# A change to a kernel

A Trainium2 kernel in Tile. Each change is traced through the code before it is run; then its result is given, and at the end why.

## The inputs

From the reference program:

~~~python
D_MODEL = 1024
BATCH = 1
SEQ = 1024
DEPTH = 1
D_MIX = D_MODEL
MLA_HEADS = 4
MLA_NOPE = 128
MLA_ROPE = 64
MLA_QK = MLA_NOPE + MLA_ROPE
MLA_V = 128
MLA_Q_LORA = 384
MLA_KV_LORA = 256
DIFF_HEADS = 4
DIFF_DQK = 64
DIFF_DV = 2 * DIFF_DQK
IN_MLA = MLA_Q_LORA + MLA_KV_LORA + MLA_ROPE
IN_DIFF_Q = DIFF_HEADS * 2 * DIFF_DQK
IN_DIFF_V = DIFF_HEADS * DIFF_DV
IN_COLS = IN_MLA + 2 * IN_DIFF_Q + IN_DIFF_V
ROPE_THETA = 10000.0
Q_BLOCK = 128
RMS_EPS = 1e-6
PEER_HEADS = 8
PEER_NKEYS = 128
PEER_EXPERTS = PEER_NKEYS * PEER_NKEYS
PEER_DK_HALF = 128
PEER_TOPK = 16
PEER_CHUNK = 128
ADA_INIT = 0.2
kernel_name = "hybrid_mla_diffattn_peer_adaln"
_drawn_inputs = setup_inputs
def setup_inputs(seed: int = 0) -> dict:
    key = jax.random.key(seed)
    keys = iter(jax.random.split(key, 40))
    def nrm(shape, scale):
        return jax.random.normal(next(keys), shape, jnp.float32) * scale
    def gain(shape):
        return 1.0 + nrm(shape, 0.02)
    L = DEPTH
    return {
        'x': nrm((BATCH, SEQ, D_MODEL), 1.0),
        'c': nrm((BATCH, D_MODEL), 1.0),
        'ada_w': nrm((L, D_MODEL, 6 * D_MODEL), ADA_INIT * D_MODEL ** -0.5),
        'ada_b': nrm((L, 6 * D_MODEL), 0.02),
        'norm1_g': gain((L, D_MODEL)),
        'w_in': nrm((L, D_MODEL, IN_COLS), D_MODEL ** -0.5),
        'mla_q_lat_g': gain((L, MLA_Q_LORA)),
        'mla_w_q_up': nrm((L, MLA_Q_LORA, MLA_HEADS * MLA_QK), MLA_Q_LORA ** -0.5),
        'mla_kv_lat_g': gain((L, MLA_KV_LORA)),
        'mla_w_kv_up': nrm((L, MLA_KV_LORA, MLA_HEADS * (MLA_NOPE + MLA_V)), MLA_KV_LORA ** -0.5),
        'mla_q_g': gain((L, MLA_QK)),
        'mla_k_g': gain((L, MLA_QK)),
        'diff_q_g': gain((L, DIFF_DQK)),
        'diff_k_g': gain((L, DIFF_DQK)),
        'diff_lq1': nrm((L, DIFF_DQK), 0.1),
        'diff_lk1': nrm((L, DIFF_DQK), 0.1),
        'diff_lq2': nrm((L, DIFF_DQK), 0.1),
        'diff_lk2': nrm((L, DIFF_DQK), 0.1),
        'diff_subln_g': gain((L, DIFF_DV)),
        'w_out': nrm((L, D_MIX, D_MODEL), D_MIX ** -0.5),
        'norm2_g': gain((L, D_MODEL)),
        'peer_w_q': nrm((L, D_MODEL, PEER_HEADS * 2 * PEER_DK_HALF), D_MODEL ** -0.5),
        'peer_sub_keys': nrm((L, PEER_HEADS, 2, PEER_NKEYS, PEER_DK_HALF), PEER_DK_HALF ** -0.5),
        'peer_u': nrm((L, PEER_EXPERTS, D_MODEL), D_MODEL ** -0.5),
        'peer_v': nrm((L, PEER_EXPERTS, D_MODEL), PEER_HEADS ** -0.5),
    }
def setup_inputs(seed=0):
    import zlib
    import numpy as np
    out = dict(_drawn_inputs(seed))
    spreads = {}
    factors = {'ada_b': 3.459,
     'norm1_g': 8.0,
     'mla_q_lat_g': 8.0,
     'mla_w_q_up': 6.224,
     'mla_kv_lat_g': 8.0,
     'mla_w_kv_up': 3.774,
     'mla_q_g': 8.0,
     'mla_k_g': 8.0,
     'diff_q_g': 8.0,
     'diff_k_g': 8.0,
     'diff_lq1': 64.0,
     'diff_lk1': 8.0,
     'diff_lq2': 8.0,
     'diff_lk2': 4.58,
     'diff_subln_g': 59.139,
     'norm2_g': 8.0,
     'peer_u': 2.927}
    for name, (base, spread) in spreads.items():
        noise = np.random.default_rng([zlib.crc32(name.encode()), seed]).standard_normal(out[name].shape)
        drawn = base * np.exp(spread * noise) if base else spread * noise
        out[name] = __import__('jax').numpy.asarray(drawn.astype(out[name].dtype))
    for name, factor in factors.items():
        out[name] = (out[name] * factor).astype(out[name].dtype)
    return out
~~~

## The kernel

This version passes the check below. Parts that the changes do not touch are left out, as marked.

~~~python
import math
from contextlib import ExitStack
import numpy as np
import concourse.bass as bass
import concourse.tile as tile
from concourse import mybir
from concourse._compat import with_exitstack
from concourse.masks import make_identity
FT = mybir.dt.float32
FR = mybir.dt.float32r
I32 = mybir.dt.int32
U32 = mybir.dt.uint32
# ... lines 13 to 16 left out
PSUM = bass.MemoryType.PSUM
DRAM = bass.MemoryType.DRAM
D = 1024
# ... lines 20 to 27 stand in the diff
DIFF_SCALE = 64 ** -0.5
LAMBDA_INIT = 0.8 - 0.6 * math.exp(-0.3 * 0)
RB = 32
# ... lines 31 to 45 stand in the diff
        waiting = set()
        moved = False
        for st in sorted(live, key=lambda x: x[2]):
            try:
                c = next(st[0])
            except StopIteration:
                live.remove(st)
                moved = True
                break
            if c is not None:
                st[2] += c / st[1]
                yield c
                moved = True
                break
            waiting.add(id(st))
        if not moved:
            raise RuntimeError("streams wait for each other")
        front = [x[2] for x in live if id(x) not in waiting]
        for st in live:
            if id(st) in waiting and front:
                st[2] = max(st[2], min(front))
def run(g):
    for _ in g:
        pass
@with_exitstack
def decoder_layer(ctx: ExitStack, tc: tile.TileContext, a, out):
    nc = tc.nc
    const = ctx.enter_context(tc.tile_pool(name="const", bufs=1, side="left"))
    trunk = ExitStack()
    tconst = trunk.enter_context(tc.tile_pool(name="tconst", bufs=1, reuse_waits="tile", side="right"))
# ... lines 76 to 87 stand in the diff
    init = ExitStack()
# ... lines 89 to 96 stand in the diff
        return tp.tile([P, 4, P], FT, name="tp")
    def dtile(name, shape):
        return dram.tile(shape, FT, name=name)
    modd = dtile("modd", [6, D])
    x1d = dtile("x1d", [NT, P, D])
    h2d = dtile("h2d", [NT, P, D])
    h2td = dtile("h2td", [P, 2, 8, TOK])
# ... lines 104 to 108 left out
    vmd, vdd = (dtile(n, [NT, P, 512]) for n in ("vmd", "vdd"))
    gd = dtile("gd", [P, P // NJ, TOK // GB, NJ, GB])
# ... lines 111 to 135 left out
    def rows(ap, offset, n, dst, eng=None):
# ... lines 137 to 141 left out
    def ada(g, wp):
        bt = wp.tile([P, 512], FT, name="abias", bufs=1)
# ... lines 144 to 147 left out
        ps = bank()
# ... lines 149 to 212 left out
    def groups(ps, G, n, w, name):
        sq = w.tile([P, G, n], FT, name="sq", bufs=1)
        nc.scalar.activation(sq, ps, AF.Square)
        ss = small.tile([P, G], FT, name="ss_" + name)
        nc.vector.tensor_reduce(out=ss, in_=sq, axis=AX.X, op=OP.add)
# ... lines 218 to 220 left out
    def split(src, hi, lo, eng=None):
        nc.scalar.activation(hi, src, AF.Copy)
        (eng or nc.vector).tensor_sub(lo, src, hi.bitcast(FT))
    def split_scaled(src, g, hi, lo):
        nc.scalar.activation(hi, src, AF.Copy, scale=g)
        nc.vector.scalar_tensor_tensor(lo, src, g, hi.bitcast(FT), op0=OP.mult, op1=OP.subtract)
    def passes(out, ah, al, bh, bl, start, stop):
        nc.tensor.matmul(out, ah, bh, start=start, stop=False)
        nc.tensor.matmul(out, ah, bl, start=False, stop=False)
        nc.tensor.matmul(out, al, bh, start=False, stop=stop)
    def project(t0, n):
        ts = range(t0, t0 + n)
        with ExitStack() as c1:
# ... lines 234 to 236 left out
            wn = pool(c1, "wn", 2)
            wp = pool(c1, "wp", 9)
            w2 = pool(c1, "w2", 2)
            hH = hp.tile([P, 8, n * P], FR, name="hH")
            hL = hp.tile([P, 8, n * P], FR, name="hL")
            win = a["w_in"].rearrange("(k p) n -> k p n", p=P)
            def loadw(c0, m):
                hs, ls = [], []
                for k in range(8):
                    w = wr.tile([P, 512], FT, name="wraw")
                    nc.sync.dma_start(w[:, :m], win[k, :, c0:c0 + m])
                    h = wp.tile([P, 512], FR, name="wh")
                    l = wp.tile([P, 512], FR, name="wl")
                    split(w[:, :m], h[:, :m], l[:, :m])
                    hs.append(h)
                    ls.append(l)
# ... lines 253 to 259 stand in the diff
            loadx(t0 + 1)
            def load_up(name, K, m):
                w = [up.tile([P, 2304], FR, name=f"wup{i}")[:, :K * m].rearrange("p (k n) -> p k n", n=m)
# ... lines 263 to 278 left out
            def norm(t):
                if t not in xs:
                    loadx(t)
                xt = xs.pop(t)
                xn = wn.tile([P, D], FT, name="xn", bufs=1)
                ss = small.tile([P, 1], FT, name="ss1")
                nc.scalar.activation(xn, xt, AF.Square, accum_out=ss)
                r = rstd(ss, D, "n1")
                nc.vector.tensor_scalar(xn, xt, r, None, op0=OP.mult)
                for b in range(2):
# ... lines 289 to 291 left out
                    hf = wn.tile([P, 4, P], FT, name="hf")
# ... lines 293 to 300 left out
                    o = (slice(None), slice(4 * b, 4 * b + 4), slice((t - t0) * P, (t - t0 + 1) * P))
                    split(hf, hH[o], hL[o])
            def proj(w, m, t, ps):
                tt = slice((t - t0) * P, (t - t0 + 1) * P)
                for k in range(8):
                    passes(ps[:, :m], hH[:, k, tt], hL[:, k, tt], w[0][k][:, :m], w[1][k][:, :m], k == 0, k == 7)
            def normed(ps, n, name):
                sq = w2.tile([P, 512], FT, name="sq", bufs=1)
# ... lines 309 to 315 stand in the diff
                pt = tpt()
                h, l = (w2.tile([P, 3, P], FR, name=f"ql{i}") for i in range(2))
# ... lines 318 to 322 left out
            def up_proj(out, x, w, n, c0, c1):
                for k in range(n):
                    passes(out, x[0][:, k, :], x[1][:, k, :], w[0][:, k, c0:c1], w[1][:, k, c0:c1], k == 0, k == n - 1)
            def heads(ps, G, n, name):
                r = groups(ps, G, n, w2, name)
                y = w2.tile([P, G, n], FT, name="nat")
                nc.vector.tensor_mul(y, ps, r[:, :, None].to_broadcast([P, G, n]))
                return y
            def rope(y, tab, G):
                A = w2.tile([P, G, 64], FT, name="ropeA", bufs=1)
                B = w2.tile([P, G, 64], FT, name="ropeB", bufs=1)
                nc.vector.tensor_mul(A, y, tab[:, None, 0:64].to_broadcast([P, G, 64]))
                nc.vector.tensor_mul(B, y, tab[:, None, 64:128].to_broadcast([P, G, 64]))
                z = w2.tile([P, G, 64], FT, name="roped", bufs=1)
                nc.vector.tensor_sub(z[:, :, 0:32], A[:, :, 0:32], B[:, :, 32:64])
                nc.vector.tensor_add(z[:, :, 32:64], A[:, :, 32:64], B[:, :, 0:32])
                zz = w2.tile([P, G, P], FR, name="zz")
                nc.scalar.activation(zz[:, :, 0:64], z, AF.Copy)
                nc.vector.tensor_sub(zz[:, :, 64:128], z, zz[:, :, 0:64].bitcast(FT))
                return zz.bitcast(FT)
            def stage(src, dst, G, dt=FR):
                st = w2.tile([P, 4, P], dt, name="stage", bufs=3)
                nc.scalar.activation(st[:, :G, :], src, AF.Copy)
                nc.scalar.dma_start(dst, st[:, :G, :].bitcast(FT))
            def stage_split(src, dst, g):
                h = w2.tile([P, 4, P], FR, name="stage", bufs=3)
                l = w2.tile([P, 4, P], FR, name="stage", bufs=3)
# ... lines 350 to 352 left out
            def lagged(*stages):
                st = {}
                for k in range(t0, t0 + n + len(stages) - 1):
                    for i, (f, cost) in enumerate(stages):
                        if t0 <= k - i < t0 + n:
                            st[k - i] = f(k - i, slice((k - i) * P, (k - i + 1) * P), st.get(k - i))
                            yield cost
# ... lines 360 to 376 left out
            def lq1(t, tt, ql):
# ... lines 378 to 380 left out
                y = heads(pu.rearrange("p (g n) -> p g n", n=128), 4, 128, "qn")
                z = heads(pv[:, 0:256].rearrange("p (g n) -> p g n", n=64), 4, 64, "qp")
# ... lines 383 to 386 left out
            yield from lagged((lq0, 4.0), (lql, 0.5), (lq1, 3.0), (lq2, 1.0))
# ... lines 388 to 390 left out
            def lk0(t, tt, _):
                ps = bank()
                proj(wk, 320, t, ps)
                y = normed(ps, 256, "lk")
                z = heads(ps[:, 256:320].rearrange("p (g n) -> p g n", n=64), 1, 64, "kp")
# ... lines 396 to 400 left out
            def lk1(t, tt, kl):
                pu, pv = bank(), bank()
                up_proj(pu, kl, wkv_up, 2, 0, 512)
                up_proj(pv, kl, wkv_up, 2, 512, 1024)
                y = heads(pu.rearrange("p (g n) -> p g n", n=128), 4, 128, "kn")
# ... lines 406 to 410 left out
            yield from lagged((lk0, 3.0), (lkl, 0.5), (lk1, 3.0), (lk2, 0.5))
            wdk = loadw(1216, 512)
            def diff(w, tab, dst):
                def d0(t, tt, _):
                    ps = bank()
                    proj(w, 512, t, ps)
                    y = heads(ps.rearrange("p (g n) -> p g n", n=64), 8, 64, "d")
# ... lines 418 to 423 left out
            yield from diff(wdq, rope_table("diff_q_g"), dqd)
            wdv = loadw(1728, 512)
            yield from diff(wdk, rope_table("diff_k_g"), dkd)
            for t in ts:
                ps = bank()
                proj(wdv, 512, t, ps)
                stage(ps[:, :512].rearrange("p (g n) -> p g n", n=P),
                      vdd[t].rearrange("p (g n) -> p g n", n=P), 4, FT)
# ... lines 432 to 438 stand in the diff
            hdm = pool(c1, "hdm", 2)
            kp = pool(c1, "kp", 1)
            nk = t0 + n
            N = n * P
            hs = slice(t0 * P, nk * P)
            kpT = kp.tile([P, nk * P], FR, name="kpT")
            nc.sync.dma_start(kpT.bitcast(FT), kpd[:, :nk * P])
            def softmax(ps, L, l, name):
# ... lines 447 to 451 left out
                p = ap.tile([P, nk * P], FT, name=name, bufs=1 if name == "p2" else 2)
                ls = small.tile([P, 1], FT, name="ls") if len(ps) > 1 else None
                for i, (b, c, e) in enumerate(ps):
                    nc.scalar.activation(p[:, c:e], b[:, :e - c], AF.Exp, bias=nm[:, 0:1], accum_out=ls if i else l)
                if len(ps) > 1:
# ... lines 457 to 467 stand in the diff
                        o = b[:, c - c0:e - c0]
                        for j, (u, v) in enumerate(terms):
                            nc.tensor.matmul(o, u, v[:, c:e], start=(j == 0), stop=(e < L and j == len(terms) - 1))
                    if e0 == L:
# ... lines 472 to 478 stand in the diff
                    e = min(b + 4, m)
                    for k in range(b, e):
                        nc.tensor.transpose(pt[:, k - b, :], w[:, k * P:(k + 1) * P], ident)
                    nc.scalar.activation(pT[:, b:e, :], pt[:, :e - b, :], AF.Copy)
# ... lines 483 to 489 stand in the diff
                if vx is vmd:
                    nc.sync.dma_start(qf[:, 0:3], qx[:, h, :, hs])
# ... lines 492 to 496 left out
                        nc.sync.dma_start(qf[64 * r:64 * r + 64, 2:4], qx[64 - 64 * r:128 - 64 * r, h, :, hs])
                v = hdd.tile([P, nk, P], FT, name="hv" + z, bufs=1)
# ... lines 499 to 505 stand in the diff
                for i in range(e):
                    nc.tensor.transpose(pt[:, i, :], on[:, i, :], ident)
                o = (slice(None), h, slice(i0 * P, (i0 + e) * P))
                split_scaled(pt[:, :e].rearrange("p i n -> p (i n)"), g, mH[o], mL[o])
            def unit(kind, h, i, head):
                L = (t0 + i + 1) * P
                qs = slice(i * P, (i + 1) * P)
                o = i % 4
                if i == 0:
                    head["kvq"] = load(kd, vmd, qd, h, "m") if kind == "m" else load(dkd, vdd, dqd, h, "d")
                if o == 0:
                    head["l"] = small.tile([P, 2, 4], FT, name="l" + kind)
                l = head["l"]
                k, v, q = head["kvq"]
                if kind == "m":
                    ps = scores(((q[:, 0, qs], k[:, 0]), (q[:, 0, qs], k[:, 1]), (q[:, 1, qs], k[:, 0]),
                                 (q[:, 2, qs], kpT), (q[:, 3, qs], kpT)), L)
                    w = softmax(ps, L, l[:, 0, o:o + 1], "pm")
                    yield
                else:
                    ps = scores(((q[:, 0, qs], k[:, 0]), (q[:, 2, qs], k[:, 0])), L)
                    w = softmax(ps, L, l[:, 0, o:o + 1], "pd")
                    ps = scores(((q[:, 1, qs], k[:, 1]), (q[:, 3, qs], k[:, 1])), L)
                    p2 = softmax(ps, L, l[:, 1, o:o + 1], "p2")
# ... lines 530 to 532 left out
                    nc.vector.scalar_tensor_tensor(w[:, :L], p2[:, :L], f, w[:, :L], op0=OP.mult, op1=OP.add)
                    yield
                pT = turned(w, L)
                yield
                if o == 0:
                    head["od"] = bank("ov").rearrange("p (a b) -> p a b", b=P)
                od = head["od"]
                m = L // P
                for j in range(m):
                    nc.tensor.matmul(od[:, o], pT[:, j, :], v[:, j, :], start=(j == 0), stop=(j == m - 1))
# ... lines 543 to 545 left out
                r1 = small.tile([P, 4], FT, name="r1" + kind)
                nc.vector.reciprocal(r1[:, :e], l[:, 0, :e])
# ... lines 548 to 563 stand in the diff
                    live.append(unit(*units[step]))
                for u in list(reversed(live)):
                    if next(u, 0) == 0:
                        live.remove(u)
                yield 0.35 * (t0 + n / 2)
# ... lines 569 to 576 stand in the diff
            sh2r = rows(modd, 3 * D, D, wo.tile([P, D], FT, name="sh2r"), nc.sync)
            sc2r = rows(modd, 4 * D, D, wo.tile([P, D], FT, name="sc2r"), nc.sync)
            n2r = rows(a["norm2_g"], 0, D, w2.tile([P, D], FT, name="h2n"), nc.sync)
            nc.vector.tensor_scalar(sc2r, sc2r, 1.0, math.sqrt(D), op0=OP.add, op1=OP.mult)
            nc.vector.tensor_mul(sc2r, sc2r, n2r)
            x1 = [wo.tile([P, D], FT, name=f"x1_{i}") for i in range(n)]
            for i in range(n):
                nc.sync.dma_start(x1[i], xin[t0 + i])
            for c in range(2):
                cs = slice(c * 512, (c + 1) * 512)
                hl = []
                for k in range(8):
                    w = wp.tile([P, 512], FT, name="wraw", bufs=3)
                    nc.sync.dma_start(w, wv[k, :, cs])
                    h = wp.tile([P, 512], FR, name="wh")
                    l = wp.tile([P, 512], FR, name="wl")
                    split(w, h, l, nc.gpsimd if t0 else None)
                    hl.append((h, l))
                for i in range(n):
                    ps = bank()
                    qs = slice(i * P, (i + 1) * P)
                    for k in range(8):
                        passes(ps, mH[:, k, qs], mL[:, k, qs], *hl[k], k == 0, k == 7)
                    y = w2.tile([P, 512], FT, name="yg")
                    nc.vector.tensor_mul(y, ps, g1r[:, cs])
                    nc.vector.tensor_add(x1[i][:, cs], x1[i][:, cs], y)
                    yield 5.2
# ... lines 604 to 606 left out
                    nc.sync.dma_start(x1d[t], x1[i])
                    h2 = w2.tile([P, D], FT, name="h2n")
                    ss = small.tile([P, 1], FT, name="ss2")
                    nc.scalar.activation(h2, x1[i], AF.Square, accum_out=ss)
                    r = rstd(ss, D, "n2")
                    nc.vector.scalar_tensor_tensor(h2, x1[i], r, sc2r, op0=OP.mult, op1=OP.mult)
                    nc.vector.tensor_add(h2, h2, sh2r)
                    nc.sync.dma_start(h2d[t], h2)
                    for b in range(2):
                        pt = tpt()
                        for k in range(4):
                            nc.tensor.transpose(pt[:, k, :], h2[:, (4 * b + k) * P:(4 * b + k + 1) * P], ident)
                        o = (slice(None), slice(4 * b, 4 * b + 4), slice(i * P, (i + 1) * P))
                        split(pt, h2H[o], h2L[o])
                    yield 1.0
# ... lines 622 to 638 stand in the diff
                    h = wp.tile([P, 256], FR, name="wh")
                    l = wp.tile([P, 256], FR, name="wl")
# ... lines 641 to 655 stand in the diff
                        nc.tensor.matmul(pt[:, j, :], qh[:, j, i * P:(i + 1) * P], keys[:, 2 * cg + j, :],
                                         start=True, stop=True)
                    sc = w2.tile([P, 2, P], FT, name="sc")
                    nc.scalar.activation(sc, pt[:, 0:2, :], AF.Copy)
                    r = R[t0 + i]
                    for j in range(2):
                        c = 2 * cg + j
                        top16(r["sv"][:, c, :], r["si"][:, c, :], sc[:, j, :], w2, P)
                    yield 0.5
# ... lines 665 to 671 left out
    def routing(t, rp):
# ... lines 673 to 675 left out
        fv = rp.tile([P, 8, 16], FT, name="fv")
        fp = rp.tile([P, 8, 16], U32, name="fp")
        for h0 in range(0, 8, 4):
            hs = slice(h0, h0 + 4)
            cand = rp.tile([P, 4, 112], FT, name="cand")
# ... lines 681 to 684 left out
            for h in range(4):
                top16(fv[:, h0 + h, :], fp[:, h0 + h, :], cand[:, h, :], rp, 112)
                yield 1.3
        sf = rp.tile([P, 16, 16], BF, name="sf")
        nc.vector.tensor_copy(sf, si)
        sfv = sf.rearrange("p (h q) k -> p h q k", q=2)
        pu = rp.tile([P, 2, 8, 16], U32, name="pu")
        nc.vector.tensor_scalar(pu[:, 0], fp, 4, None, op0=OP.logical_shift_right)
        nc.vector.tensor_scalar(pu[:, 1], fp, 2, None, op0=OP.logical_shift_right)
        pf = rp.tile([P, 3, 8, 16], FT, name="pf")
        nc.vector.tensor_copy(pf[:, 0:2], pu)
        nc.vector.tensor_copy(pf[:, 2], fp)
        ab = rp.tile([P, 2, 8, 16], FT, name="ab")
# ... lines 698 to 701 left out
        yield 1.2
        e = rp.tile([P, 2, 8, 16], FT, name="e")
        for q in range(2):
            for h0 in range(0, 8, 4):
                hs = slice(h0, h0 + 4)
                oh = rp.tile([P, 4, 16, 16], BF, name="oh")
                nc.vector.tensor_tensor(oh, ab[:, q, hs, :, None].to_broadcast([P, 4, 16, 16]),
                                        iota16[:, None, None, :].to_broadcast([P, 4, 16, 16]), op=OP.is_equal)
                yield 1.2
# ... lines 711 to 717 stand in the diff
        nc.vector.tensor_reduce(out=gs, in_=g, axis=AX.X, op=OP.add)
        gr = rp.tile([P, 8], FT, name="grec")
        nc.vector.reciprocal(gr, gs)
# ... lines 721 to 727 stand in the diff
            nc.vector.scalar_tensor_tensor(ei, ev[:, 0], 128.0, ev[:, 1], op0=OP.mult, op1=OP.add)
            r.update(ef=ef, ei=ei)
        else:
# ... lines 731 to 739 stand in the diff
                pt = tpt()
                for q in range(2):
                    nc.tensor.transpose(pt[:, q, :], r["e"][:, q, :], ident)
                nc.tensor.transpose(pt[:, 2, :], r["g"].rearrange("p h k -> p (h k)"), ident)
                T = gp.tile([P, 4, P], FT, name="T", bufs=1)
                nc.vector.tensor_copy(T[:, 0:3, :], pt[:, 0:3, :])
                nc.vector.tensor_scalar(T[:, 3, :], pt[:, 2, :], -1.0, None, op0=OP.mult)
# ... lines 747 to 753 stand in the diff
                        c = b * GB + m0
# ... lines 755 to 761 stand in the diff
                            elif who == "A":
                                nc.scalar.activation(B[:, m, :], iota128, AF.Abs, bias=nj[:, c + m:c + m + 1])
# ... lines 764 to 768 left out
                        pg = bank("pg").rearrange("p (a b) -> p a b", b=P) if "pg" in PS else tpt()
                        for o in range(4):
# ... lines 771 to 777 stand in the diff
            yield from routing(ts[0], rp)
# ... lines 779 to 785 stand in the diff
        vs = {t: [("v", t, s) for s in range(P)] for t in ts}
        evs += rs[ts[0]]
        for m in range(RB):
            evs += us[ts[0]][4 * m:4 * m + 4] + rs[ts[1]][m:m + 1]
        for i, t in enumerate(ts):
            nxt = us[ts[i + 1]] if i + 1 < len(ts) else []
            nxr = rs[ts[i + 2]] if i + 2 < len(ts) else []
# ... lines 793 to 795 left out
            for m in range(RB):
                evs += vs[t][4 * m:4 * m + 4] + nxt[4 * m:4 * m + 4] + nxr[m:m + 1]
            evs += [("x", t, 0), ("x", t, 1)]
        gs = [e for e in evs if e[0] in "uvx"]
        st = {t: {} for t in ts}
        got = []
        def fetch(n):
            while len(got) < min(n, len(gs)):
                kind, t, s = gs[len(got)]
                if "ready" not in R[t] or kind == "v" and "eT" not in st[t]:
                    break
                u = gath.tile([P, D], FT, name="gath")
                if kind == "x":
                    rows(modd, 5 * D, D, u, nc.sync) if s else nc.sync.dma_start(u, x1d[t])
                    got.append(u)
                    continue
                tab, idx = ((a["peer_u"], R[t]["ei"][:, s:s + 1]) if kind == "u" else
                            (a["peer_v"], st[t]["eT"][:, s % 4, s // 4:s // 4 + 1]))
# ... lines 814 to 817 left out
        cost = [PACE[0 if t == ts[0] else 1] if kind == "u" else PACE[2] if kind == "r" else 1.0
                for kind, t, s in evs]
        done, N = 0.0, sum(cost)
        for e, (kind, t, s) in enumerate(evs):
            q = st[t]
            if kind == "r":
                q.setdefault("route", routing(t, rp))
                next(q["route"], None)
                if s == len(rs[t]) - 1:
                    run(q["route"])
            elif kind == "u":
                if s == P - 4 * NG:
                    pt = tpt()
                    nc.tensor.transpose(pt[:, 0, :], R[t]["ef"], ident)
                    q["eT"] = w.tile([P, 4, RB], I32, name="eT")
                    nc.vector.tensor_copy(q["eT"], pt[:, 0, :].rearrange("p (k m) -> p k m", m=RB))
                if s == 0:
                    q["h2"] = w.tile([P, D], FT, name="h2", bufs=1)
                    nc.sync.dma_start(q["h2"], h2d[t])
                    q["dots"] = w.tile([P, P], FT, name="dots")
                nc.vector.scalar_tensor_tensor(got[n], got[n], 1.0, q["h2"], op0=OP.mult, op1=OP.mult,
                                               accum_out=q["dots"][:, s:s + 1])
                n += 1
            elif kind == "p" and s == 0:
                q["co"] = w.tile([P, P], FT, name="co", bufs=1)
                nc.scalar.activation(q["co"], q["dots"], AF.Gelu)
                nc.vector.tensor_mul(q["co"], q["co"], R[t]["g"].rearrange("p h k -> p (h k)"))
            elif kind == "p" and s == 1:
                pt = tpt()
                nc.tensor.transpose(pt[:, 0, :], q["co"], ident)
                q["cT"] = w.tile([P, 4, RB], FT, name="cT", bufs=1)
# ... lines 849 to 855 stand in the diff
                for c in range(2):
                    for k in range(4):
                        nc.tensor.matmul(q["y"][RB * k:RB * k + RB, c, :],
                                         z[:, k, m % 2, RB - 1 - m:2 * RB - 1 - m],
                                         got[n + k][:, c * 512:(c + 1) * 512], start=(m == 0), stop=(m == RB - 1),
                                         skip_group_check=True, tile_position=(0, RB * k))
                if m % 2 == 0 and m + 2 < RB:
                    nc.vector.tensor_copy(zb[(m // 2 + 1) % 2][:, :, :, RB - 1], q["cT"][:, :, m + 2:m + 4])
                n += 4
            elif kind == "x":
                if s:
                    x1, g2 = got[n - 1], got[n]
                    nc.vector.tensor_mul(g2, q["y"].rearrange("p a b -> p (a b)"), g2)
                    nc.vector.tensor_add(x1, x1, g2)
                    nc.sync.dma_start(out.rearrange("(t p) d -> t p d", p=P)[t], x1)
                n += 1
# ... lines 872 to 895 stand in the diff
            def load_u(n):
# ... lines 897 to 899 left out
            def split_u(n):
                if n < 2 * P:
                    us[n] = (up.tile([P, 4, P], FR, name="uh"), up.tile([P, 4, P], FR, name="ul"))
# ... lines 903 to 911 left out
            def split_v(n):
                if n < 2 * P:
                    vs[n] = (vp.tile([P, 512], FR, name="vh"), vp.tile([P, 512], FR, name="vl"))
                    split(vr.pop(n), *vs[n], nc.gpsimd if n < VP else None)
                    load_v(n + 2)
            def load_g(n):
                if n < NGR:
# ... lines 919 to 936 stand in the diff
                if j % NJ == NJ - 1:
                    load_g(j // NJ + 1)
            def split_c(j):
                cs[j] = (cp.tile([P, TOK], FR, name="CH"), cp.tile([P, TOK], FR, name="CL"))
                split(ct.pop(j), *cs[j])
            def mm_v(g, c, i):
                nv[0] += 1
                pv = bank() if nv[0] % 2 else tpt().rearrange("p a b -> p (a b)")
                qs = slice(i * P, (i + 1) * P)
                for jj in range(NJ):
                    n = (2 * g + c) * NJ + jj
                    ch, cl = cs[g * NJ + jj]
                    passes(pv, ch[:, qs], cl[:, qs], *vs[n], jj == 0, jj == NJ - 1)
                return pv
            def add_y(g, c, i, pv):
                if g == 0:
# ... lines 953 to 959 stand in the diff
                    prog[0] = next(sg, 2.0)
            for n in range(2):
                load_u(n)
            for k in range(8):
                nc.sync.dma_start(h2[:, :, k, :].bitcast(FT), h2td[:, :, k, :])
            for n in range(2):
                load_v(n)
# ... lines 967 to 973 stand in the diff
            def retire():
# ... lines 975 to 978 left out
            def last(c, i):
# ... lines 980 to 1000 stand in the diff
                    retire()
# ... lines 1002 to 1028 left out
                if jj % 2 == 1 and (g >= 0 or jj == 3):
                    n1 = (2 * g + jj // 2 + 1) * NJ
                    split_v(n1)
# ... lines 1032 to 1055 stand in the diff
            yield from g
    def ada_rest():
        with tc.tile_pool(name="ada1", bufs=2, side="left", reuse_waits="tile") as wa:
# ... lines 1059 to 1077 stand in the diff
                                   dtype=np.float64).astype(np.float32)
    ang = (np.arange(S, dtype=np.float32)[:, None] * inv[None, :]).astype(np.float64)
    return np.concatenate([np.cos(ang), np.sin(ang)], axis=1).astype(np.float32)
def kernel(**inputs):
    import concourse.bacc as bacc
    from concourse.bass_utils import run_bass_kernel_spmd
# ... lines 1084 to 1086 left out
    arr = {
        "x": i["x"].reshape(S, D), "c": col(i["c"].reshape(-1)), "ada_w": i["ada_w"][0],
# ... lines 1089 to 1094 left out
        "peer_w_q": i["peer_w_q"][0], "peer_u": i["peer_u"][0], "peer_v": i["peer_v"][0].reshape(P, P, D).transpose(1, 0, 2).reshape(P * P, D),
# ... lines 1096 to 1107 left out
    a = {k: nc.dram_tensor("in_" + k, v.shape, mybir.dt.from_np(v.dtype), kind="ExternalInput").ap()
         for k, v in arr.items()}
    out = nc.dram_tensor("out", (S, D), FT, kind="ExternalOutput").ap()
# ... lines 1111 to 1113 left out
    return r.results[0]["out"].reshape(1, S, D)
~~~

## The check

Each version is built for the chip and then run in the instruction-level simulator with its race detector on. The run must end, and the outputs must be finite and agree with the reference within bounds. A version can fail by a data race, a semaphore race, a deadlock, NaN or inf, wrong values, a read of memory that it has not written, or a refusal by the build. The simulator fills memory that was never written with NaN and refuses most reads of bytes that still belong to an earlier tile. Tile gives a tile its slot at its first write; tiles of one tag take their slots in the order in which the code first writes them, while other ready work may be reordered; a deadlock over slots is found when the kernel is built.

## Change 1, to the kernel above

~~~diff
--- before.py
+++ after.py
@@ -20,8 +20,10 @@
 S = 1024
 P = 128
 NT = S // P
-DT = 5
-TOK = DT * P
+A0, AN = 0, 2
+D0, DN = 2, 4
+B0, BN = 6, 2
+TOK = DN * P
 EPS = 1e-6
 NEG = -3.0e38
 MLA_SCALE = 192 ** -0.5
@@ -31,15 +33,15 @@
 GB = 32
 NA, NB = 3, 3
 PACE = (1.3, 1.05, 1.5)
-SHARE = ['PAPDPAPD', 'PAPDPAPD', 'PAPDPAPD', 'PDADPDAD', 'DDADPDAD']
+SHARE = ['PAPAPAPD', 'PAPAPAPD', 'PAPAPAPD', 'PAPDPAPD']
 NJ = 4
 LAGS = 3
 AHEAD = 2
 PG = 2
 LAGV = 2
 UP, VP = 8, 8
-WQ = (8, 4)
-WO = (12, 9)
+WQ = {A0: 8, D0: 7, B0: 4}
+WO = {A0: 12, D0: 9, B0: 9}
 def weave(*streams):
     live = [[g, sp, 0.0] for g, sp in streams]
     while live:
@@ -76,12 +78,15 @@
     small = trunk.enter_context(tc.tile_pool(name="small", bufs=4, reuse_waits="tile", side="right"))
     dram = ctx.enter_context(tc.tile_pool(name="dram", bufs=1, space=DRAM))
     tp = ctx.enter_context(tc.tile_pool(name="tp", bufs=2, space=PSUM))
+    ys = ctx.enter_context(tc.tile_pool(name="ys", bufs=1, space=PSUM, reuse_waits="tile"))
     PS = {}
     def banks(cx, **n):
         for name, bufs in n.items():
             PS[name] = cx.enter_context(tc.tile_pool(name=name, bufs=bufs, space=PSUM, reuse_waits="tile"))
             cx.callback(PS.pop, name)
-    LEFT = ("route", "lists", "mp0", "rp", "gp")
+    LEFT = ("route", "lists", "mp0", "rp", "gp", "dsw", "dzp", "gathA")
+    def dense(t):
+        return D0 <= t < D0 + DN
     def pool(cx, name, bufs):
         return cx.enter_context(tc.tile_pool(name=name, bufs=bufs, reuse_waits="tile",
                                              side="left" if name in LEFT else "right"))
@@ -89,8 +94,6 @@
     ip = init.enter_context(tc.tile_pool(name="init", bufs=1, side="right"))
     def ctile(shape, name, dt=FT, p=None):
         return (p or tconst).tile(shape, dt, name=name)
-    def mmt():
-        return PS["mm"].tile([P, 1024], FT, name="mm")
     def bank(name="pj"):
         return PS[name].tile([P, 512], FT, name=name)
     def tpt():
@@ -253,7 +256,7 @@
                 return hs, ls
             xs = {}
             def loadx(t):
-                xs[t] = wn.tile([P, D], FT, name="xt")
+                xs[t] = wn.tile([P, D], FT, name="xt", bufs=2 if t0 == A0 else 1)
                 nc.sync.dma_start(xs[t], xin[t])
             loadx(t0)
             wlat = loadw(0, 384)
@@ -309,7 +312,7 @@
                 ss = small.tile([P, 1], FT, name="ss_" + name)
                 nc.scalar.activation(sq[:, :n], ps[:, :n], AF.Square, accum_out=ss)
                 r = rstd(ss, n, name)
-                y = w2.tile([P, 512], FT, name="lat")
+                y = w2.tile([P, 512], FT, name="lat", bufs=1)
                 nc.vector.tensor_scalar(y[:, :n], ps[:, :n], r, None, op0=OP.mult)
                 return y
             def latent(y, n, g):
@@ -432,7 +435,7 @@
                 yield 5.2
     def attend(t0, n, mH, mL):
         with ExitStack() as c1:
-            banks(c1, **(dict(mm=2, ov=1, pg=1) if t0 else dict(sc=4, ov=2)))
+            banks(c1, **(dict(sc=2, ov=1, pg=1) if t0 == B0 else dict(sc=3, ov=1)))
             ap = pool(c1, "ap", 3)
             pp = pool(c1, "pp", 2)
             hdd = pool(c1, "hdd", 2)
@@ -457,11 +460,7 @@
                     nc.vector.tensor_add(l, l, ls)
                 return p
             def scores(terms, L):
-                if t0:
-                    m = mmt()
-                    ps = [(m, 0, L)]
-                else:
-                    ps = [(bank("sc"), c, min(c + 512, L)) for c in range(0, L, 512)]
+                ps = [(bank("sc"), c, min(c + 512, L)) for c in range(0, L, 512)]
                 for b, c0, e0 in ps:
                     for c in range(c0, e0, 512):
                         e = min(c + 512, e0)
@@ -472,7 +471,7 @@
                         nc.tensor.matmul(b[:, L - P - c0:L - c0], identb, mask, start=False, stop=True)
                 return ps
             def turned(w, L):
-                pT = pp.tile([P, nk, P], FT, name="pT", bufs=2 if t0 else 3)
+                pT = pp.tile([P, nk, P], FT, name="pT", bufs=2 if t0 == B0 else 3)
                 m = L // P
                 for b in range(0, m, 4):
                     pt = tpt()
@@ -483,7 +482,7 @@
                 return pT
             def load(kx, vx, qx, h, z):
                 hd = hdm if z == "m" else hdd
-                k = hd.tile([P, 2, nk * P], FR, name="hk" + z, bufs=1 if z == "d" and t0 else 2)
+                k = hd.tile([P, 2, nk * P], FR, name="hk" + z, bufs=1 if z == "d" and t0 == B0 else 2)
                 nc.sync.dma_start(k.bitcast(FT), kx[:, h, :, :nk * P])
                 q = hd.tile([P, 4, N], FR, name="hq" + z)
                 qf = q.bitcast(FT)
@@ -499,7 +498,7 @@
                 nc.sync.dma_start(v, vx[0:nk, :, h * P:(h + 1) * P].rearrange("t p n -> p t n"))
                 return k, v, q
             def mixed(od, i0, e, g, f, h):
-                on = pp.tile([P, 4, P], FT, name="on", bufs=1 if t0 else 2)
+                on = pp.tile([P, 4, P], FT, name="on", bufs=1 if t0 == B0 else 2)
                 nc.vector.tensor_mul(on[:, :e], od[:, :e], f[:, :, None].to_broadcast([P, e, P]))
                 yield
                 pt = tpt()
@@ -548,16 +547,16 @@
                 if kind == "m":
                     yield from mixed(od, i - o, e, 1.0, r1[:, :e], h)
                 else:
-                    sq = pp.tile([P, 4, P], FT, name="of", bufs=1 if t0 else 2)
+                    sq = pp.tile([P, 4, P], FT, name="of", bufs=1 if t0 == B0 else 2)
                     nc.vector.tensor_mul(sq[:, :e], od[:, :e], r1[:, :e, None].to_broadcast([P, e, P]))
-                    so = pp.tile([P, 4, P], FT, name="on", bufs=1 if t0 else 2)
+                    so = pp.tile([P, 4, P], FT, name="on", bufs=1 if t0 == B0 else 2)
                     nc.scalar.activation(so[:, :e], sq[:, :e], AF.Square)
                     ss = small.tile([P, 4], FT, name="ssd")
                     nc.vector.tensor_reduce(out=ss[:, :e], in_=so[:, :e], axis=AX.X, op=OP.add)
                     r = rstd(ss[:, :e], 128, "od")
                     yield from mixed(sq, i - o, e, gsub, r, 4 + h)
             heads = {(kind, h): {} for kind in "md" for h in range(4)}
-            units = ([(kind, h, i, heads[kind, h]) for h in range(4) for kind in "md" for i in range(n)] if t0 else [(kind, h, i, heads[kind, h]) for h in range(4) for i in range(n) for kind in "md"])
+            units = [(kind, h, i, heads[kind, h]) for h in range(4) for i in range(n) for kind in "md"]
             live = []
             for step in range(len(units) + LAGS):
                 if step < len(units):
@@ -569,8 +568,8 @@
     def output(t0, n, mH, mL, h2H, h2L):
         with ExitStack() as c1:
             wo = pool(c1, "wo", 1)
-            banks(c1, **(dict(pj=6 - PG, pg=PG) if t0 else dict(pj=6)))
-            wp = pool(c1, "wop", WO[t0 > 0])
+            banks(c1, **(dict(pj=3, pg=1) if t0 == B0 else dict(pj=4)))
+            wp = pool(c1, "wop", WO[t0])
             w2 = pool(c1, "w3", 2)
             wv = a["w_out"].rearrange("(k p) n -> k p n", p=P)
             g1r = rows(modd, 2 * D, D, wo.tile([P, D], FT, name="g1r"), nc.sync)
@@ -622,17 +621,16 @@
     def queries(t0, n, h2H, h2L, wp):
         N = n * P
         with ExitStack() as c1:
-            banks(c1, **(dict(pj=6 - PG, pg=PG) if t0 else dict(mm=3)))
+            banks(c1, **(dict(pj=3, pg=1) if t0 == B0 else dict(pj=4)))
             w2 = pool(c1, "w4", 2)
             keys = w2.tile([P, 16, P], FT, name="keys", bufs=1)
             nc.sync.dma_start(keys, a["sub_keys"])
             wq = a["peer_w_q"].rearrange("(k p) n -> k p n", p=P)
             for i in range(n):
-                p = lists if t0 + i < DT else route
+                p = lists if dense(t0 + i) else route
                 R[t0 + i] = dict(sv=p.tile([P, 16, 16], FT, name="sv"), si=p.tile([P, 16, 16], U32, name="si"))
-            C = N if N <= 512 else N // 2
             for cg in range(8):
-                ps = [mmt() if N > 512 else bank() for _ in range(2)]
+                ps = [bank() for _ in range(2)]
                 for k in range(8):
                     w = wp.tile([P, 256], FT, name="wraw")
                     nc.sync.dma_start(w, wq[k, :, cg * 256:(cg + 1) * 256])
@@ -641,15 +639,11 @@
                     split(w, h, l, nc.gpsimd if t0 else None)
                     for j in range(2):
                         js = slice(j * P, (j + 1) * P)
-                        for o in range(N // C):
-                            cs = slice(o * C, (o + 1) * C)
-                            passes(ps[j][:, o * 512:o * 512 + C], h[:, js], l[:, js], h2H[:, k, cs], h2L[:, k, cs],
-                                   k == 0, k == 7)
+                        passes(ps[j][:, :N], h[:, js], l[:, js], h2H[:, k, :], h2L[:, k, :], k == 0, k == 7)
                     yield 0.33 * n
                 qh = w2.tile([P, 2, N], FT, name="qh")
                 for j in range(2):
-                    nc.scalar.activation(qh[:, j, :].rearrange("p (o c) -> p o c", c=C),
-                                         ps[j].rearrange("p (o c) -> p o c", c=512)[:, 0:N // C, 0:C], AF.Copy)
+                    nc.scalar.activation(qh[:, j, :], ps[j][:, :N], AF.Copy)
                 for i in range(n):
                     pt = tpt()
                     for j in range(2):
@@ -711,7 +705,7 @@
                 nc.vector.tensor_mul(oh, oh, sfv[:, hs, q, None, :].to_broadcast([P, 4, 16, 16]))
                 nc.vector.tensor_reduce(out=e[:, q, hs], in_=oh, axis=AX.X, op=OP.add)
                 yield 1.7
-        g = (rp if t < DT else route).tile([P, 8, 16], FT, name="g")
+        g = (rp if dense(t) else route).tile([P, 8, 16], FT, name="g")
         nc.vector.tensor_sub(g, fv, fv[:, :, 0:1].to_broadcast([P, 8, 16]))
         nc.scalar.activation(g, g, AF.Exp)
         gs = rp.tile([P, 8], FT, name="gsum")
@@ -721,7 +715,7 @@
         nc.vector.tensor_mul(g, g, gr[:, :, None].to_broadcast([P, 8, 16]))
         r["g"] = g
         ev = e.rearrange("p q h k -> p q (h k)")
-        if t >= DT:
+        if not dense(t):
             ef = route.tile([P, 128], FT, name="ef")
             nc.vector.scalar_tensor_tensor(ef, ev[:, 1], 128.0, ev[:, 0], op0=OP.mult, op1=OP.add)
             ei = route.tile([P, 128], I32, name="ei")
@@ -731,9 +725,8 @@
             r["e"] = ev
         r["ready"] = True
         yield 2.0
-    def route_dense(ts):
+    def route_dense(ts, rp):
         with ExitStack() as c1:
-            rp = pool(c1, "rp", 1)
             gp = pool(c1, "gp", 2)
             def matrix(t):
                 r = R.pop(t)
@@ -747,7 +740,7 @@
                 nj = gp.tile([P, P], FT, name="nj", bufs=1)
                 nc.vector.tensor_scalar(nj, pt[:, 1, :], -1.0, None, op0=OP.mult)
                 for b in range(P // GB):
-                    gs = gp.tile([P, P, GB], FT, name="gs")
+                    gs = gp.tile([P, P, GB], FT, name="gs", bufs=1)
                     for m0 in range(0, GB, 4):
                         A = gp.tile([P, 4, P], FT, name="A", bufs=NA)
                         B = gp.tile([P, 4, P], FT, name="B", bufs=NB)
@@ -755,7 +748,7 @@
                         nc.vector.tensor_tensor(A, T[:, 0, c:c + 4, None].to_broadcast([P, 4, P]),
                                                 iota128[:, None, :].to_broadcast([P, 4, P]), op=OP.is_equal)
                         for m in range(4):
-                            who = SHARE[t][(m0 + m) % 8]
+                            who = SHARE[t - D0][(m0 + m) % 8]
                             if who == "P":
                                 nc.gpsimd.tensor_scalar(B[:, m, :], iota128, T[:, 1, c + m:c + m + 1],
                                                         T[:, 2, c + m:c + m + 1], op0=OP.is_equal, op1=OP.mult)
@@ -771,7 +764,7 @@
                             nc.tensor.matmul(pg[:, o, :], A[:, o, :], B[:, o, :], start=True, stop=True)
                         nc.scalar.activation(gs[:, :, m0:m0 + 4].rearrange("p j t -> p t j"), pg, AF.Copy)
                         yield 1.2
-                    nc.scalar.dma_start(gd[:, :, t * (P // GB) + b].rearrange("p a j t -> p a (j t)"),
+                    nc.scalar.dma_start(gd[:, :, (t - D0) * (P // GB) + b].rearrange("p a j t -> p a (j t)"),
                                       gs.rearrange("p (a j) t -> p a (j t)", j=NJ))
             ts = list(ts)
             yield 10.0
@@ -779,7 +772,8 @@
             for t, nxt in zip(ts, ts[1:] + [None]):
                 yield from weave((matrix(t), 1.0), (routing(nxt, rp) if nxt else iter(()), 0.8))
     NG = 7
-    def gathered(ts, w, rp, gath, zb):
+    NGA = 5
+    def gathered(ts, w, rp, gath, zb, NG):
         evs = []
         rs = {t: [("r", t, s) for s in range(18)] for t in ts}
         us = {t: [("u", t, s) for s in range(P)] for t in ts}
@@ -849,7 +843,7 @@
                 nc.vector.tensor_copy(q["cT"], pt[:, 0, :].rearrange("p (k m) -> p k m", m=RB))
             elif kind == "p":
                 nc.vector.tensor_copy(zb[0][:, :, :, RB - 1], q["cT"][:, :, 0:2])
-                q["y"] = PS["ys"].tile([P, 2, 512], FT, name="y")
+                q["y"] = ys.tile([P, 2, 512], FT, name="y")
             elif kind == "v" and s % 4 == 3:
                 m = s // 4
                 z = zb[(m // 2) % 2]
@@ -872,24 +866,17 @@
             fetch(n + NG)
             done += cost[e]
             yield done / N
-    def experts():
+    def experts(w, rp, zb):
         with ExitStack() as c1, tc.manual_schedule():
-            banks(c1, mm=1, ys=1, pj=2)
+            banks(c1, mu=2, pj=2)
             yp = pool(c1, "dyp", 1)
             gath = pool(c1, "dgath", NG)
-            w = pool(c1, "dsw", 2)
-            rp = pool(c1, "drp", 1)
-            zp = pool(c1, "dzp", 1)
             hp = pool(c1, "dhp", 1)
             up = pool(c1, "dup", 3)
             vp = pool(c1, "dvp", 5)
             cp = pool(c1, "dcp", 6)
             h2 = hp.tile([P, 2, 8, TOK], FR, name="h2d")
-            y = yp.tile([P, DT, 2, 512], FT, name="yd")
-            zb = [zp.tile([P, 4, 2, 2 * RB - 1], FT, name=f"zb{i}") for i in range(2)]
-            for z in zb:
-                nc.gpsimd.memset(z, 0.0)
-            C2 = TOK // 2
+            y = yp.tile([P, DN, 2, 512], FT, name="yd")
             vtab = a["peer_v"].rearrange("(j i) d -> j i d", i=P)
             NGR = P // NJ
             ur, us, vr, vs, gt, ct, cs = {}, {}, {}, {}, {}, {}, {}
@@ -919,18 +906,16 @@
                     gt[n] = cp.tile([P, TOK // GB, NJ, GB], FT, name="G", bufs=1)
                     (nc.sync if n else nc.gpsimd).dma_start(gt[n], gd[:, n])
             def mm_u(j):
-                ps = mmt().rearrange("p (a b) -> p a b", b=512)
+                ps = bank("mu")
                 for k in range(8):
                     h, l = us[2 * j + k // 4]
                     for s, mv, st in ((h, 0, k == 0), (h, 1, False), (l, 0, False)):
-                        for o in range(2):
-                            nc.tensor.matmul(ps[:, o, 0:C2], s[:, k % 4, :], h2[:, mv, k, o * C2:(o + 1) * C2],
-                                             start=st, stop=(k == 7 and s is l))
+                        nc.tensor.matmul(ps, s[:, k % 4, :], h2[:, mv, k, :], start=st, stop=(k == 7 and s is l))
                 del us[2 * j], us[2 * j + 1]
                 return ps
             def gelu(j, ps):
                 ct[j] = cp.tile([P, TOK], FT, name="C", bufs=2)
-                nc.scalar.activation(ct[j].rearrange("p (a b) -> p a b", b=C2), ps[:, :, 0:C2], AF.Gelu)
+                nc.scalar.activation(ct[j], ps, AF.Gelu)
             def weigh(j):
                 c = ct[j].rearrange("p (a b) -> p a b", b=GB)
                 nc.vector.tensor_mul(c, c, gt[j // NJ][:, :, j % NJ, :])
@@ -953,7 +938,7 @@
                     nc.vector.tensor_copy(y[:, i, c, :], pv)
                 else:
                     nc.vector.tensor_add(y[:, i, c, :], y[:, i, c, :], pv)
-            sg = gathered(list(range(DT, NT)), w, rp, gath, zb)
+            sg = gathered(list(range(B0, B0 + BN)), w, rp, gath, zb, NG)
             prog = [0.0]
             def tick(f):
                 while prog[0] < min(f, 1.0):
@@ -967,7 +952,7 @@
             load_g(0)
             for n in range(2):
                 split_u(n)
-            V = (((0, 0), (0, 1)), ((0, 2), (0, 3), (0, 4)), ((1, 0), (1, 1)), ((1, 2), (1, 3), (1, 4)))
+            V = (((0, 0), (0, 1)), ((0, 2), (0, 3)), ((1, 0), (1, 1)), ((1, 2), (1, 3)))
             pend = []
             fin = {}
             nv = [0]
@@ -980,21 +965,21 @@
                 cs = slice(c * 512, (c + 1) * 512)
                 nc.vector.tensor_mul(y[:, i, c, :], y[:, i, c, :], fin["g2"][:, cs])
                 nc.vector.tensor_add(y[:, i, c, :], y[:, i, c, :], fin["x1"][i][:, cs])
-                nc.sync.dma_start(out.rearrange("(t p) d -> t p d", p=P)[i, :, cs], y[:, i, c, :])
+                nc.sync.dma_start(out.rearrange("(t p) d -> t p d", p=P)[D0 + i, :, cs], y[:, i, c, :])
             for j in range(P + NJ):
                 if j == P:
                     tick(1.0)
                     fin["g2"] = rows(modd, 5 * D, D, gath.tile([P, D], FT, name="gath"), nc.sync)
-                    fin["x1"] = [gath.tile([P, D], FT, name="gath") for _ in range(DT)]
-                    for i in range(DT):
-                        nc.sync.dma_start(fin["x1"][i], x1d[i])
+                    fin["x1"] = [gath.tile([P, D], FT, name="gath") for _ in range(DN)]
+                    for i in range(DN):
+                        nc.sync.dma_start(fin["x1"][i], x1d[D0 + i])
                 g, jj = j // NJ - 1, j % NJ
                 blocks = [(g, c, i) for c, i in V[jj]] if g >= 0 else []
                 live = j < P
                 tk = [0]
                 def step():
                     tk[0] += 1
-                    tick((j + tk[0] / 6) / 127)
+                    tick((j + tk[0] / 5) / 127)
                 if live:
                     ps = mm_u(j)
                 while pend:
@@ -1032,24 +1017,23 @@
                     split_v(n1 + 1)
                 if live:
                     split_u(2 * j + 3)
-                while tk[0] < 6:
+                while tk[0] < 5:
                     step()
             while pend:
                 retire()
             tick(1.0)
     def block(t0, n):
         with ExitStack() as cx:
-            mp = pool(cx, "mp" if t0 else "mp0", 1)
+            mp = pool(cx, "mp0" if dense(t0) else "mp", 1)
             mH = mp.tile([P, 8, n * P], FR, name="mH")
             mL = mp.tile([P, 8, n * P], FR, name="mL")
             yield from attend(t0, n, mH, mL)
             h2H, h2L = mH, mL
-            wp = pool(cx, "wqp", WQ[t0 > 0])
+            wp = pool(cx, "wqp", WQ[t0])
             yield from output(t0, n, mH, mL, h2H, h2L)
-            if t0 < DT:
-                ds = slice(t0 * P, (t0 + n) * P)
-                nc.gpsimd.dma_start(h2td[:, 0, :, ds], h2H.bitcast(FT))
-                nc.gpsimd.dma_start(h2td[:, 1, :, ds], h2L.bitcast(FT))
+            if dense(t0):
+                nc.gpsimd.dma_start(h2td[:, 0], h2H.bitcast(FT))
+                nc.gpsimd.dma_start(h2td[:, 1], h2L.bitcast(FT))
             yield from queries(t0, n, h2H, h2L, wp)
     def chain(*gs):
         for g in gs:
@@ -1059,19 +1043,43 @@
             for g in (1, 2):
                 ada(g, wa)
                 yield 10.0
+    lists = None
+    def projected(t0, n):
+        with ExitStack() as c1:
+            banks(c1, pj=4)
+            yield from project(t0, n)
+    def paced(g, total):
+        done = 0.0
+        for f in g:
+            yield (f - done) * total
+            done = f
     with ExitStack() as c1:
-        banks(c1, pj=6)
+        banks(c1, pj=4)
         with tc.tile_pool(name="ada0", bufs=8, side="left", reuse_waits="tile") as wa:
             mod_columns(ada(0, wa))
-        run(weave((project(0, NT), 1.0), (ada_rest(), 0.2)))
+        run(weave((project(A0, AN), 1.0), (ada_rest(), 0.3)))
     init.close()
-    route = pool(ctx, "route", NT - DT)
+    route = pool(ctx, "route", AN + BN)
+    w = pool(ctx, "dsw", 2)
+    rp = pool(ctx, "rp", 1)
+    zp = pool(ctx, "dzp", 1)
+    zb = [zp.tile([P, 4, 2, 2 * RB - 1], FT, name=f"zb{i}") for i in range(2)]
+    for z in zb:
+        nc.gpsimd.memset(z, 0.0)
     with ExitStack() as c1:
-        lists = pool(c1, "lists", DT)
-        run(block(0, DT))
-        run(weave((block(DT, NT - DT), 1.0), (route_dense(range(DT)), 2.6)))
+        gath = pool(c1, "gathA", NGA)
+        run(block(A0, AN))
+        def rest():
+            nonlocal lists
+            yield from projected(D0, DN)
+            lists = pool(c1, "lists", DN)
+            yield from block(D0, DN)
+            yield from projected(B0, BN)
+            yield from weave((block(B0, BN), 1.0), (route_dense(range(D0, D0 + DN), rp), 2.6))
+        run(weave((rest(), 1.0),
+                  (paced(gathered(list(range(A0, A0 + AN)), w, rp, gath, zb, NGA), 700.0), 1.0)))
     trunk.close()
-    experts()
+    experts(w, rp, zb)
 def trig_table():
     half = 32
     inv = np.float32(1) / np.power(10000.0, np.arange(half, dtype=np.float32) / np.float32(half),
~~~

### Trace

**Step 1, the hunks in order.**
- Constants: the token tiles become A0=0/2, D0=2/4, B0=6/2; TOK goes from 640 to 512; `SHARE` has four rows; `WQ`, `WO` are keyed by t0.
- Pools: `ys` (bufs=1) is global in PSUM; `LEFT` grows; `dense(t)` is new; `mmt` goes.
- project: `xt` bufs are 2 or 1, `lat` bufs 1.
- attend: the banks become `dict(sc=2, ov=1, pg=1) if t0 == B0 else dict(sc=3, ov=1)`; scores always use `sc`; `pT`, `hk`, `on`, `of` bufs turn on B0; `units` has one order for all blocks.
- output and queries: pj=3 and pg=1, or pj=4; N ≤ 512, so one bank per j.
- routing and route_dense: `dense(t)`, indices less D0, `gs` bufs 1, `rp` passed in.
- gathered: `NG` is an argument, `y` comes from `ys`.
- experts: `mu=2, pj=2`; DN for DT; single 512-wide matmuls; ticks of 5.
- block and driver: A first, then D and B woven with the gather of A.

**Step 2, PSUM banks.** Each partition has 8 banks of 2 KiB. `tp` holds 2 × [P,4,128] fp32, which is 2 banks. `ys` holds [P,2,512], which is 2 banks. Four remain. pj=4 fits; sc=3 with ov=1 is 4; sc=2, ov=1, pg=1 is 4; pj=3 with pg=1 is 4; mu=2 with pj=2 is 4. Every total is exactly 8.

**Step 3, score chunks.** `ps = [(bank("sc"), c, min(c + 512, L)) for c in range(0, L, 512)]`. Block A has L = 128 and 256, one bank. Block D has L = 384, 512, 640, 768, at most two of three banks. Block B has L = 896 and 1024, two of two. For L=640 the second chunk has c0=512, e0=640; the mask write covers `b[:, 0:128]`, which is inside the bank. For L=1024 it covers 384:512. One unit never needs more than `sc` has, and `p[:, c:e]` reads the bank out before the next scores need it. No fault here.

**Step 4, the accumulator `od`.** The question is how many `ov` tiles are open at once.
The tile is made by `if o == 0: head["od"] = bank("ov")...`, with `head` taken from `heads[kind, h]`, so kinds "m" and "d" have separate tiles of one tag. It is written by `nc.tensor.matmul(od[:, o], pT[:, j, :], v[:, j, :], ...)` for each unit, and read by `mixed`, or by `nc.vector.tensor_mul(sq[:, :e], od[:, :e], ...)`, for the whole group. With o = i % 4, a group is all n units for n = 2 or 4.

The old `t0` branch ordered units as h, kind, i, so all "m" units of a head came before that head's first "d" unit. The old t0 = 0 branch interleaved, with ov=2. The new line is
`units = [(kind, h, i, heads[kind, h]) for h in range(4) for i in range(n) for kind in "md"]`
and `ov` is 1 everywhere. The order for a head is therefore m0, d0, m1, d1, and so on, with two groups open over one slot.

**Step 5, block A by hand (n=2).** The od matmuls of m0 take the only `ov` slot. d0 first writes od_d, which needs the release of od_m. That release needs the last accessors of od_m: the matmul of m1 and the read in `mixed` after it. In code order d0 precedes m1, so this is a cycle if nothing moves. Other ready work may be reordered, so m1 may overtake the stalled d0 matmul. The tag `pT` has 3 slots: m0 takes one and frees it after its matmul, d0 holds one, m1 takes another. Then m1 completes od_m, `mixed` reads it, the slot goes to od_d, and d0 and d1 continue. Block A can thus be rescued by reordering, and the fault is not certain there.

**Step 6, block D by hand (n=4).** `pT = pp.tile([P, nk, P], FT, name="pT", bufs=2 if t0 == B0 else 3)` gives three slots, since t0 = 2. First writes of `pT` follow code order: m0, d0, m1, d1, m2, d2, m3, d3. The yields stagger the units but each unit calls `turned` one step after its own start, so this order holds.
- m0: slot a; its od_m matmul runs; slot a is freed.
- d0: takes a slot; its od_d matmul cannot start, as od_m owns `ov`. One slot is held.
- m1: takes a free slot, runs, frees it.
- d1: held too. Two slots held.
- m2: takes the third, runs, frees it.
- d2: takes the third and holds it. Three slots held.
- m3: needs a `pT` slot. None is free.

Each holder, d0, d1 and d2, has as its reader the matmul into od_d. All those writes need od_d to have a slot. od_d waits for od_m, whose remaining accessors are the matmul of m3 into `od[:, 3]` and the group read. The matmul of m3 needs `pT` of m3, which waits for one of d0, d1, d2. The cycle is closed.

**Step 7, can reordering break it?** m3's `pT` cannot be first written before d2's, since tiles of one tag are first written in code order. od_d cannot precede od_m for the same reason. The other streams woven in hold no `pT` or `ov` tile: the gather uses `tpt` and `ys`. The pools are private to `attend(2, 4, ...)`, opened in its own ExitStack. Lines 543 to 545 are left out and presumably hold the group-end test; `od - e` reads `od[:, :e]` with one tile per head and kind, and m3 writes that tile by the printed matmul whatever they say. The cycle does not depend on them.

**Step 8, correction on wording of step 7.** The reader is `od[:, :e]`; there is no subtraction. The conclusion is unchanged.

**Step 9, block B.** With n=2 and two `pT` slots: m0 frees, d0 holds, m1 uses the other and frees. This can progress if reordering permits, as in block A.

**Step 10, remaining places.** `SHARE[t - D0]` has indices 0 to 3 for four rows. `gd` with (t − D0)·4 + b runs 0 to 15, and TOK // GB = 16. `h2td[:, 0]` is [P,8,512], as is h2H. `out[D0 + i]` for i in 0..3 covers tiles 2 to 5, while the gathers cover 0, 1, 6, 7. `mm_u` writes [P,512] in one bank with start on k=0 only. In `V`, i runs to 3 and `y` has DN=4. `fin` takes 1 + 4 = 5 `gath` tiles of 7. `zb` is zeroed by memset before either gather; afterwards only column RB−1 is rewritten, so the second gather starts with zeros elsewhere. `route` gets AN + BN = 4 slots for four tiles. The SBUF total cannot be formed from the printed lines.

**Step 11, weighing.** The `ov`/`pT` cycle in block D holds on every schedule that respects code order within a tag, and is found at build. A space refusal is only possible, not shown. The forecast is that the build reports a deadlock over slots in the attention of tiles 2 to 5.

Verdict before the run: it deadlocks (chance of passing: 5 in 100).

### Result

The version deadlocked.

~~~text
DeadlockException: Deadlock detected!
Tile hvm_6299 (needed by I-6300, InstDMACopy from kernel.py::498) is waiting for a slot of tag 'hvm' (without tag= or offset=, a tile's tag is its name) of pool 'hdd' (bufs=1); all of that tag's slots are held by hvm_5986.
Tile hvd_6345 (needed by I-6346, InstDMACopy from kernel.py::498) is waiting for a slot of tag 'hvd' (without tag= or offset=, a tile's tag is its name) of pool 'hdd' (bufs=1); all of that tag's slots are held by hvd_6011.
Tile ov_6095 (needed by I-6096, InstMatmult from kernel.py::541) is waiting for a slot of tag 'ov' (without tag= or offset=, a tile's tag is its name) of pool 'ov' (bufs=1); all of that tag's slots are held by ov_6059.
Tile hkm_7037 (needed by I-7038, InstDMACopy from kernel.py::486) is waiting for a slot of tag 'hkm' (without tag= or offset=, a tile's tag is its name) of pool 'hdm' (bufs=2); all of that tag's slots are held by hkm_6293, hkm_6659.
Tile hqm_7039 (needed by I-7040, InstDMACopy from kernel.py::490) is waiting for a slot of tag 'hqm' (without tag= or offset=, a tile's tag is its name) of pool 'hdm' (bufs=2); all of that tag's slots are held by hqm_6295, hqm_6661.
Tile pT_6272 (needed by I-6278, InstActivation from kernel.py::481) is waiting for a slot of tag 'pT' (without tag= or offset=, a tile's tag is its name) of pool 'pp' (bufs=3); all of that tag's slots are held by pT_6053, pT_6126, pT_6219.
Tile hkd_7083 (needed by I-7084, InstDMACopy from kernel.py::486) is waiting for a slot of tag 'hkd' (without tag= or offset=, a tile's tag is its name) of pool 'hdd' (bufs=2); all of that tag's slots are held by hkd_6339, hkd_6705.
Tile hqd_7085 (needed by I-7086, InstDMACopy from kernel.py::494) is waiting for a slot of tag 'hqd' (without tag= or offset=, a tile's tag is its name) of pool 'hdd' (bufs=2); all of that tag's slots are held by hqd_6341, hqd_6707.
[cut]
~~~

## Trying a fix

Step 6 found it. `ov_6095`, wanted by the matmul at 541, waits for `ov_6059`, while `pT_6272` waits at 481 for `pT_6053`, `pT_6126` and `pT_6219`: the tile of m3 behind those of d0, d1 and d2. The new `units` order brings this about. Grouping it by kind also relieves blocks A and B.

~~~diff
--- before.py
+++ after.py
@@ -557,5 +557,5 @@
                     yield from mixed(sq, i - o, e, gsub, r, 4 + h)
             heads = {(kind, h): {} for kind in "md" for h in range(4)}
-            units = [(kind, h, i, heads[kind, h]) for h in range(4) for i in range(n) for kind in "md"]
+            units = [(kind, h, i, heads[kind, h]) for h in range(4) for kind in "md" for i in range(n)]
             live = []
             for step in range(len(units) + LAGS):
~~~

All matmuls into one `od` now precede the next group's first, so the single `ov` slot passes on and each `pT` is freed by its own matmul. The former `t0` branch ran this order with one `ov` slot. PSUM stays at eight banks and no tile is added. The risk is what the deadlock hid: the long gather woven through several blocks, and the `rp` tags shared by two routing streams. Chance of passing: 64 in 100.

The patched version passed the check.

The run confirms that the grouped order removes the slot cycle and that the build's space total holds; the patched version was not run on a chip. The patch cures the fault. It gives up the interleaving of "m" and "d" units in all three blocks, though the messages name no block and fit only block D: three `pT` slots rule out block B, and block A has too few units in a head for that many `pT` tiles before the next head's `hvm` tile. For blocks A and D, `dict(sc=2, ov=2)` might keep it, untested: their L stops at 768, two banks.

## Why change 1 failed

The rule comes from Tile's slot order: an accumulator filled by several units keeps its slot until its last unit has written it and the group has been read. Another accumulator of the same tag may come before that last unit in the code only if it has a slot of its own, or if its stalled units leave an operand slot free.

In the starting kernel the interleaved order stood only beside `ov=2`. Blocks with `ov=1` ran all "m" units of a head before that head's "d" units.

On a chip. The build stops while the instructions are being ordered, so no program exists and nothing reaches a chip.

The trace in hindsight. The right cause was reached, and steps 4 and 6 decided it.

One false wording: step 7 says "`od - e` reads"; the code's reader is `od[:, :e]`, as step 8 itself states. Step 7 also guesses that the unseen lines "presumably hold the group-end test"; the printed matmul suffices without it. Recounted, the 8 PSUM banks of step 2 and the L values of step 3 hold.

Steps 5 and 9 left blocks A and B open; no run reports on either separately under the interleaved order. The SBUF total that step 10 could not form did fit: the patched version settles that the bank and pool counts suffice with the grouped order.

To carry over. When a change interleaves units that each add to a multi-unit accumulator, or cuts that accumulator's pool, count how many accumulators are open at once. If they outnumber the slots, count how many stalled units hold the operand slots that the first accumulator's remaining units still need.
